# A change to a kernel

A Trainium2 kernel in Tile. Each change is traced through the code before it is run; then its result is given, and at the end why.

## The inputs

From the reference program:

~~~python
D_MODEL = 1024
BATCH = 1
SEQ = 1024
DEPTH = 1
GRID_W = 64
EPS = 1e-6
ATTN_HEADS = 8
ATTN_KV_HEADS = 2
ATTN_HEAD_DIM = 64
ATTN_WIDTH = ATTN_HEADS * ATTN_HEAD_DIM
KV_WIDTH = ATTN_KV_HEADS * ATTN_HEAD_DIM
Q_BLOCK = 128
ROPE_THETA = 10000.0
MLSTM_HEADS = 4
MLSTM_HEAD_DIM = 128
MLSTM_WIDTH = MLSTM_HEADS * MLSTM_HEAD_DIM
MLSTM_CHUNK = 64
CONV_WIDTH = 5
N_GATES = 4 * MLSTM_HEADS
FORGET_BIAS_LO = 3.0
FORGET_BIAS_HI = 6.0
MIX_WIDTH = ATTN_WIDTH + MLSTM_WIDTH
IN_PROJ_WIDTH = ATTN_WIDTH + 2 * KV_WIDTH + 4 * MLSTM_WIDTH + N_GATES
FFN_HIDDEN = 256 * ((8 * D_MODEL + 3 * 256 - 1) // (3 * 256))
HEAD_DIM = 64
MIX_WIDTH_2 = D_MODEL
FOX_HEADS = (MIX_WIDTH_2 // 2) // HEAD_DIM
SWA_Q_HEADS = (MIX_WIDTH_2 // 2) // HEAD_DIM
SWA_KV_HEADS = 2
SWA_GROUP = SWA_Q_HEADS // SWA_KV_HEADS
WINDOW = 128
RMS_EPS = 1e-6
FOX_W = FOX_HEADS * HEAD_DIM
SWA_W = SWA_Q_HEADS * HEAD_DIM
SWA_KV_W = SWA_KV_HEADS * HEAD_DIM
_drawn_inputs = setup_inputs
def setup_inputs(seed=0):
    out = dict(first_inputs(seed))
    for name, value in second_inputs(seed + 1).items():
        if name != "x":
            out[name + "_2"] = value
    return out
def setup_inputs(seed=0):
    import zlib
    import numpy as np
    out = dict(_drawn_inputs(seed))
    spreads = {}
    factors = {'norm_mix_g': 8.0,
     'q_norm_g': 8.0,
     'k_norm_g': 8.0,
     'conv_b': 200.0,
     'mlstm_norm_g': 33.208,
     'norm_ffn_g': 3.961,
     'final_norm_g': 8.108,
     'sinks_2': 64.0,
     'b_ada_2': 5.733,
     'g_pre_2': 3.399,
     'g_post_2': 13.622}
    for name, (base, spread) in spreads.items():
        noise = np.random.default_rng([zlib.crc32(name.encode()), seed]).standard_normal(out[name].shape)
        drawn = base * np.exp(spread * noise) if base else spread * noise
        out[name] = jnp.asarray(drawn.astype(out[name].dtype))
    for name, factor in factors.items():
        out[name] = (out[name] * factor).astype(out[name].dtype)
    return out
~~~

## The kernel

This version passes the check below. Parts that the changes do not touch are left out, as marked.

~~~python
import math
from contextlib import ExitStack
import numpy as np
import concourse.bass as bass
import concourse.tile as tile
from concourse import mybir
F32 = mybir.dt.float32
F32R = mybir.dt.float32r
BF16 = mybir.dt.bfloat16
I32 = mybir.dt.int32
AF = mybir.ActivationFunctionType
ALU = mybir.AluOpType
AX = mybir.AxisListType
PSUM = bass.MemoryType.PSUM
DRAM = bass.MemoryType.DRAM
P = 128
D = 1024
S = 1024
NT = S // P
NK = D // P
# ... lines 21 to 27 left out
class Kernel:
    def __init__(self, tc, ins, out):
        self.tc, self.nc, self.i, self.out = tc, tc.nc, ins, out
    def dbg(self, name, ap):
        if name in DIAG:
            self.nc.sync.dma_start(DIAG[name], ap)
    def pool(self, name, bufs=1, space=None, side=None):
        kw = {"name": name, "bufs": bufs}
        if space is not None:
            kw["space"] = space
        else:
            kw["side"] = side or "right"
            kw["reuse_waits"] = "tile"
        return self.tc.tile_pool(**kw)
    def raw(self):
        return self.wp.tile([P, 1056], F32, name="wr", tag="wr", bufs=2)
    def page(self, src, n, g=None, wide=False):
        nc = self.nc
        raw = self.raw()
        nc.sync.dma_start(raw[:, :n], src)
        if g is not None:
            nc.gpsimd.tensor_tensor(raw[:, :n], raw[:, :n], g[:, :n], op=ALU.mult)
        if wide:
            hi, lo = (self.w2.tile([P, 1056], F32R, name=x, tag=x, bufs=4) for x in ("vh", "vl"))
        else:
            hi, lo = (self.wp.tile([P, 1024], F32R, name=x, tag=x, bufs=2) for x in ("wh", "wl"))
        nc.scalar.activation(hi[:, :n], raw[:, :n], AF.Copy)
        nc.vector.tensor_sub(lo[:, :n], raw[:, :n], hi[:, :n].bitcast(F32))
        return hi, lo
    def split(self, hi, lo, src, scale=1.0):
        nc = self.nc
        nc.scalar.activation(hi, src, AF.Copy, scale=scale)
        if scale == 1.0:
            nc.vector.tensor_sub(lo, src, hi.bitcast(F32))
        else:
            nc.vector.scalar_tensor_tensor(lo, src, scale, hi.bitcast(F32), op0=ALU.mult, op1=ALU.subtract)
    def mm3(self, ps, l, r, first, last):
        mm = self.nc.tensor.matmul
# ... lines 66 to 77 stand in the diff
        nc.gpsimd.tensor_scalar(t, ss, scale, EPS, op0=ALU.mult, op1=ALU.add)
        nc.gpsimd.tensor_tensor(t, t, self.mhalf[:, 0:1].to_broadcast([P, n]), op=ALU.pow)
        return t
    def run(self):
        nc, tc = self.nc, self.tc
        with ExitStack() as st:
            e = st.enter_context
            self.cp = e(self.pool("const", side="left"))
            self.wp = e(self.pool("w", side="left"))
# ... lines 87 to 93 stand in the diff
            self.block2()
    def constants(self):
        nc, cp = self.nc, self.cp
# ... lines 97 to 123 left out
    def cond(self, name):
# ... lines 125 to 129 left out
    def mod_half(self, pool, cond, src, c0, wa=4):
# ... lines 131 to 140 left out
    def mod_col(self, pool, cond, src, j, bias, wa=4):
# ... lines 142 to 150 left out
    def mod_row(self, pool, cond, src, j, bias_src, wa=4):
        nc = self.nc
        d = self.dp.tile([1, D], F32, name=f"drow{j}_{src.tensor.name}")
        for h in range(2):
            c = slice(j * D + h * 512, j * D + (h + 1) * 512)
            acc = self.mod_half(pool, cond, src, c.start, wa)
            ps = self.psB()
            nc.tensor.matmul(ps[0:1, :], self.ones[:, 0:1], acc, start=True, stop=True)
            b = pool.tile([1, 512], F32, name="mb", tag="mb", bufs=1)
            nc.sync.dma_start(b, bias_src[0:1, c])
            nc.vector.tensor_add(b, ps[0:1, :], b)
            nc.sync.dma_start(d[:, h * 512:(h + 1) * 512], b)
        return d
# ... lines 164 to 169 left out
    def h_tiles(self, ks=range(NK), halves=range(2)):
        mk = lambda n: self.hp.tile([P, 512], F32R, name=n, tag="h", bufs=self.hbufs)
        return {(x, k): (mk(f"hh{x}{k}"), mk(f"hl{x}{k}")) for x in halves for k in ks}
    def sumsq(self, pool, x, scale=1.0):
        nc = self.nc
        junk = pool.tile([P, D], F32, name="junk", tag="junk", bufs=1)
        ss = pool.tile([P, 1], F32, name="ss", tag="ss", bufs=2)
        nc.scalar.activation(junk, x, AF.Square, accum_out=ss)
# ... lines 178 to 189 left out
    def proj_tok(self, hT, groups, t):
        c = slice(t % 4 * P, (t % 4 + 1) * P)
        for k in range(NK):
# ... lines 193 to 197 left out
            for ps, r in groups:
                mm(ps, l[1], r[k][0], start=False, stop=(k == NK - 1))
    def proj_T(self, hT, page, half, ps, width=P):
        for k in range(NK):
            s = slice(k * width, (k + 1) * width)
            self.mm3(ps, (page[0][:, s], page[1][:, s]), hT[half, k], k == 0, k == NK - 1)
    def pages_tok(self, src, per, width, wide=True):
        r = []
        for p in range(src.shape[0]):
            hi, lo = self.page(src[p], per * width, wide=wide)
            for q in range(per):
                s = slice(q * width, (q + 1) * width)
                r.append((hi[:, s], lo[:, s]))
        return r
    def block1(self):
        nc, i, dp = self.nc, self.i, self.dp
# ... lines 214 to 222 stand in the diff
            def norm(t):
                x = xs[t]
# ... lines 225 to 227 left out
                nc.vector.tensor_scalar(x, x, r[:, 0:1], None, op0=ALU.mult)
            sc1 = self.mod_col(p0, cond, i["w_ada"], 1, bada, 12)
            for t in range(4):
                norm(t)
            sh1 = self.mod_col(p0, cond, i["w_ada"], 0, bada, 12)
            G1 = self.gcol("norm_mix_g", sc1)
            self.to_hT(p0, xs[:4], 0, G1, sh1, hT)
            for t in range(4, 8):
# ... lines 236 to 265 stand in the diff
        v_d = self.dp.tile([4, P, NT, P], F32, name="v_d")
        gb = p.tile([P, NT, 16], F32, name="gb")
        gbias = p.tile([P, 16], F32, name="gbias")
        nc.sync.dma_start(gbias, i["gate_b"].to_broadcast([P, 16]))
        w = self.pages_tok(i["w_vg"], 2, 528)
        for t in range(NT):
            v = p.tile([P, 512], F32, name="ev", tag="ev", bufs=2)
            for half in range(2):
                ps = self.psC()
                c = slice(half * 264, (half + 1) * 264)
                self.proj_tok(hT, [(ps[:, :264], [(x[:, c], y[:, c]) for x, y in w])], t)
                m = 264 if half == 0 else 248
                nc.scalar.activation(v[:, c.start:c.start + m], ps[:, :m], AF.Copy)
# ... lines 279 to 285 stand in the diff
        ng = p.tile([P, 512], F32, name="ng")
        nc.sync.dma_start(ng, i["mlstm_norm_g"].to_broadcast([P, 512]))
        nc.vector.tensor_scalar(ng, ng, 0.5, None, op0=ALU.mult)
        w = self.pages_tok(i["w_o"], 2, 512)
        for t in range(NT):
            a = self.psC()
            self.proj_tok(hT, [(a, w)], t)
            og = p.tile([P, 512], F32, name="ev", tag="ev", bufs=2)
            nc.scalar.activation(og, a, AF.Tanh, scale=0.5)
# ... lines 295 to 322 stand in the diff
        a, z, z2 = t("lsa"), t("lsz"), t("lsq")
        nc.scalar.activation(a, x, AF.Abs)
        nc.scalar.activation(a, a, AF.Exp, scale=-1.0)
        nc.vector.tensor_scalar(z, a, 2.0, None, op0=ALU.add)
# ... lines 327 to 330 left out
        for j in range(15, 0, -2):
            nc.vector.tensor_mul(out, out, z2)
            nc.vector.tensor_scalar(out, out, 1.0 / j, None, op0=ALU.add)
        nc.vector.scalar_tensor_tensor(out, out, 2.0, z, op0=ALU.mult, op1=ALU.mult)
# ... lines 335 to 338 left out
    def mem_gates(self, p, gb):
        nc = self.nc
        t64 = lambda n: p.tile([P, 64], F32, name=n)
        gv = gb.rearrange("p c (d f h) -> p d c f h", d=2, f=2)
# ... lines 343 to 347 left out
        ps = self.psB()
# ... lines 349 to 357 left out
        for d in range(2):
# ... lines 359 to 374 left out
            for n, c in enumerate(order):
# ... lines 376 to 379 left out
                nc.vector.tensor_tensor_scan(r, zero[:, 0:1].to_broadcast([4, P]), r, mc[:, c:c + 1], op0=ALU.add, op1=ALU.max)
# ... lines 381 to 383 left out
            M = X[:, 0:S]
# ... lines 385 to 390 left out
        nc.scalar.activation(fl, fl, AF.Exp, scale=-1.0)
        mm = p.tile([P, 2, 4, 16], F32, name="mm")
        for d in range(2):
            for h in range(4):
                nc.sync.dma_start(mm[:, d, h, :], md[d][h:h + 1, S:S + 16].to_broadcast([P, 16]))
# ... lines 396 to 401 left out
                                 mm[:, d, :, 8:16].rearrange("p h c -> p c h"))
        nc.scalar.activation(ws, ws, AF.Exp)
# ... lines 404 to 415 stand in the diff
        st = T("st")
        for half in range(2):
            ps = self.psB()
            for c in range(4):
# ... lines 420 to 431 stand in the diff
            nc.scalar.activation(W, W, AF.Exp)
            nc.vector.tensor_mul(W, W, st)
            qw = Mb
            nc.gpsimd.tensor_tensor(qw, g["mm"][:, d, h, 0:8].unsqueeze(2).to_broadcast([P, NT, P]), Mb, op=ALU.subtract)
            nc.scalar.activation(qw, qw, AF.Exp)
            nc.vector.scalar_tensor_tensor(qw, q3, KS, qw, op0=ALU.mult, op1=ALU.mult)
            kw = T("kw")
            for half in range(2):
                ps = self.psB()
                for c in range(4):
                    nc.tensor.transpose(ps[:, c * P:(c + 1) * P], k3[:, half * 4 + c, :], self.ident)
                nc.vector.tensor_tensor(kw[:, half * 4:half * 4 + 4, :], ps.rearrange("p (c t) -> p c t", t=P),
                                        col("ws")[:, half * 4:half * 4 + 4].unsqueeze(2).to_broadcast([P, 4, P]), op=ALU.mult)
            order = list(range(NT)) if d == 0 else list(range(NT - 1, -1, -1))
            C = p.tile([P, NT, 129], F32, name="C", tag="C", bufs=1)
            for n in range(0, NT - 1, 3):
                ps = self.psB()
                cs = order[n:min(n + 3, NT - 1)]
                for x, c in enumerate(cs):
                    nc.tensor.matmul(ps[:, x * 129:(x + 1) * 129], kw[:, c, :], v1[:, c, :], start=True, stop=True)
                for x, c in enumerate(cs):
                    nx = order[n + x + 1]
                    if n + x == 0:
                        nc.vector.tensor_copy(C[:, nx, :], ps[:, 0:129])
                    else:
                        nc.vector.scalar_tensor_tensor(C[:, nx, :], C[:, c, :], g["dec"][:, d, h, c:c + 1],
                                                       ps[:, x * 129:(x + 1) * 129], op0=ALU.mult, op1=ALU.add)
            for n in range(0, NT, 3):
                cs = order[n:min(n + 3, NT)]
                ps = self.psB()
                for x, c in enumerate(cs):
                    o = ps[:, x * 129:(x + 1) * 129]
                    first = c == order[0]
                    nc.tensor.matmul(o, W[:, c, :], v1[:, c, :], start=True, stop=first)
                    if not first:
                        nc.tensor.matmul(o, qw[:, c, :], C[:, c, :], start=False, stop=True)
# ... lines 468 to 477 left out
                for x, c in enumerate(cs):
                    if d == 0:
                        nc.scalar.activation(hsum[:, c, :], psv[:, x, :P], AF.Copy, scale=den[:, x:x + 1])
                    else:
# ... lines 482 to 498 stand in the diff
                nc.tensor.transpose(ps[:, c * P:(c + 1) * P], hsum[:, half * 4 + c, :], self.ident)
            s = slice(half * 512, (half + 1) * 512)
            self.split(yh[:, s], yl[:, s], ps)
        ym = self.dp.tile([2, P, S], F32, name=f"ym_d{h}")
        nc.sync.dma_start(ym[0], yh.bitcast(F32))
        nc.sync.dma_start(ym[1], yl.bitcast(F32))
        self.dbg(f"ymem{h}", yh.bitcast(F32))
        return ym
    def rope_tile(self, p, ps, n, tab, r, half):
# ... lines 508 to 510 left out
        if r is not None:
            xn = p.tile([P, 512], F32, name="xn", bufs=2)
            nc.vector.tensor_tensor(v3(xn), v3(ps), r.unsqueeze(2).to_broadcast([P, n, 64]), op=ALU.mult)
        else:
            xn = p.tile([P, 512], F32, name="xn", bufs=2)
            nc.scalar.activation(xn[:, :w], ps[:, :w], AF.Copy)
        y = p.tile([P, 512], F32, name="yr", bufs=2)
        nc.vector.tensor_tensor(v3(y), v3(xn), tab[:, 0:1, :].to_broadcast([P, n, 64]), op=ALU.mult)
# ... lines 519 to 526 left out
    def q_stack(self, p, y, q_d, t, scale=1.0):
        nc = self.nc
        s = p.tile([P, 8, 2, 64], F32R, name="stk", bufs=2)
        self.split(s[:, :, 0, :], s[:, :, 1, :], y, scale)
        flat = s.rearrange("p h x d -> p (h x d)")
        for half in range(2):
            pt = self.psB()
            for c in range(4):
                hh = half * 4 + c
                nc.tensor.transpose(pt[:, c * P:(c + 1) * P].bitcast(F32R), flat[:, hh * P:(hh + 1) * P], self.identr)
            o = p.tile([P, 4, P], F32, name="qo", bufs=3)
            nc.scalar.activation(o, pt.rearrange("p (h t) -> p h t", t=P), AF.Copy)
            nc.sync.dma_start(q_d[half * 4:half * 4 + 4, :, t * P:(t + 1) * P].rearrange("h p t -> p h t"), o)
    def k_stack(self, p, y, k_d, t):
        nc = self.nc
        s = p.tile([P, 2, 2, 2, 64], F32R, name="stk2", bufs=2)
        self.split(s[:, :, 0, 0, :], s[:, :, 1, 0, :], y)
        nc.gpsimd.tensor_scalar(s[:, :, :, 1, :], s[:, :, :, 0, :].bitcast(F32), 1.0, 1.0, op0=ALU.mult, op1=ALU.mult)
        flat = s.rearrange("p j x y d -> p (j x y d)")
        pt = self.psB()
        for c in range(4):
            nc.tensor.transpose(pt[:, c * P:(c + 1) * P].bitcast(F32R), flat[:, c * P:(c + 1) * P], self.identr)
# ... lines 549 to 559 stand in the diff
                nc.sync.dma_start(t[:, 0, :], i[n].to_broadcast([P, 64]))
                t4 = t.rearrange("p x (a b c) -> p x a b c", b=2, c=16)
                nc.vector.tensor_copy(t4[:, 1], t4[:, 0, :, ::-1, :])
            nc.vector.tensor_scalar(gq, gq, QS, None, op0=ALU.mult)
            for which in range(2):
                w = self.pages_tok(i["w_q"], 2, 512) if which == 0 else self.pages_tok(i["w_kv"], 4, 256, False)
# ... lines 566 to 572 stand in the diff
                    ss = p.tile([P, 8], F32, name="ss8", bufs=2)
                    nc.vector.tensor_reduce(ss[:, :nh], sq[:, :n].rearrange("p (h d) -> p h d", d=64), axis=AX.X, op=ALU.add)
                    r = self.rstd(p, ss[:, :nh], nh, 1.0 / 64, f"a{which}")
                    tab = p.tile([P, 2, 64], F32, name="tab", bufs=2)
                    nc.sync.dma_start(tab, i["rope1"][t])
                    nc.gpsimd.tensor_tensor(tab, tab, gk if which else gq, op=ALU.mult)
                    y = self.rope_tile(p, ps, nh, tab, r, 16)
                    if which == 0:
# ... lines 581 to 597 stand in the diff
                    pt = self.pt_tiles(p, NT)
                    for u in range(2):
                        c = slice((qp * 2 + u) * P, (qp * 2 + u + 1) * P)
                        s = self.psA()
                        for half in range(2):
                            w = slice(half * 512, (half + 1) * 512)
                            nc.tensor.matmul(s[:, w], q[x][:, c], k[0][:, w], start=True, stop=False)
                            nc.tensor.matmul(s[:, w], q[x][:, c], k[1][:, w], start=False, stop=True)
                        nm = p.tile([P, 1], F32, name="nm", tag="nm", bufs=4)
                        nc.vector.tensor_reduce(nm, s, axis=AX.X, op=ALU.max, negate=True)
# ... lines 608 to 620 stand in the diff
        nc.sync.dma_start(pi_, i["positions_2"])
        pos = p.tile([P, NT], F32, name="pos")
# ... lines 623 to 627 left out
        nc.vector.tensor_tensor(ang, pos.unsqueeze(2).to_broadcast([P, NT, 32]), fr.unsqueeze(1).to_broadcast([P, NT, 32]), op=ALU.mult)
# ... lines 629 to 631 left out
        for q in range(4):
            u = 2.0 ** (math.floor(math.log2(rest)) - 6)
            parts.append(math.floor(rest / u) * u)
            rest -= parts[-1]
        parts.append(rest)
        big = 12582912.0
        for w in range(2):
            nc.vector.tensor_scalar(kk, ang, 1 / two_pi, 0.0 if w == 0 else 0.25, op0=ALU.mult, op1=ALU.add)
            nc.vector.tensor_scalar(kk, kk, big, big, op0=ALU.add, op1=ALU.subtract)
            for n, c in enumerate(parts):
                nc.vector.scalar_tensor_tensor(r, kk, -c, ang if n == 0 else r, op0=ALU.mult, op1=ALU.add)
            if w == 1:
                nc.vector.tensor_scalar(r, r, math.pi / 2, None, op0=ALU.add)
            nc.vector.tensor_scalar(r, r, 3.1415925, -3.1415925, op0=ALU.min, op1=ALU.max)
            if w == 0:
                nc.scalar.activation(tab[:, :, 1, 32:], r, AF.Sin)
                nc.vector.tensor_scalar(tab[:, :, 1, 0:32], tab[:, :, 1, 32:], -1.0, None, op0=ALU.mult)
# ... lines 649 to 651 left out
        self.rope2_d = self.dp.tile([NT, P, P], F32, name="rope2_d")
        nc.sync.dma_start(self.rope2_d.rearrange("t p n -> p t n"), tab.rearrange("p t x d -> p t (x d)"))
        self.dbg("rope2", tab)
    def load_r(self, p, ds, tag, bufs=2):
        r = []
        for x, d in enumerate(ds):
            t = p.tile([P, S], F32R, name=f"{tag}{x}", tag=tag, bufs=bufs)
            self.nc.gpsimd.dma_start(t, d.bitcast(F32R))
# ... lines 660 to 670 stand in the diff
        nc.gpsimd.tensor_scalar(pr[:, :w], pr[:, :w], sm[:, 0:1], 1.0, op0=ALU.mult, op1=ALU.mult)
        for k0 in range(0, n, 4):
            m = min(4, n - k0)
            ps = self.psB()
            for c in range(m):
                nc.tensor.transpose(ps[:, c * P:(c + 1) * P], pr[:, (k0 + c) * P:(k0 + c + 1) * P], self.ident)
            d = [x[k0 // 4][:, :m, u * P:(u + 1) * P] for x in pt]
            self.split(d[0], d[1], ps[:, :m * P].rearrange("p (c t) -> p c t", t=P))
    def pv(self, pt, n0, n1, V):
        nc = self.nc
        o = self.psB()
        for kt in range(n1):
            c = slice(0 if kt < n0 else P, 256)
            for x in range(2):
                nc.tensor.matmul(o[:, c], V(kt), pt[x][kt // 4][:, kt % 4, c], start=(kt == 0 and x == 0), stop=(kt == n1 - 1 and x == 1))
        return o
    def join(self, p, O):
        nc = self.nc
        f = p.tile([P, 256], F32, name="of", tag="of", bufs=2)
        nc.scalar.activation(f[0:64, :], O[0][64:128, :256], AF.Copy)
        nc.vector.tensor_add(f[0:64, :], O[0][0:64, :256], f[0:64, :])
        nc.scalar.activation(f[64:128, :], O[1][0:64, :256], AF.Copy)
        nc.vector.tensor_add(f[64:128, :], O[1][64:128, :256], f[64:128, :])
        return f
# ... lines 695 to 698 left out
    def out_groups(self, yT, src, post):
        mm = self.nc.tensor.matmul
        n = 0
        for ch in range(2):
            w = self.pages_tok(src[ch], 2, 512)
            for half in range(2):
                if n % 2 == 0:
# ... lines 706 to 712 stand in the diff
                        l = [x[:, t * P:(t + 1) * P] for x in yT[half, k]]
# ... lines 714 to 728 stand in the diff
        hT = {}
        with self.pool("o1") as p:
            g1 = self.row(p, g1_d, "g1")
            for t in range(NT):
                nc.sync.dma_start(self.x2[t], i["x"][t * P:(t + 1) * P, :])
            xh = []
            sc2 = self.mod_col(p, cond, i["w_ada"], 4, bada)
            sh2 = self.mod_col(p, cond, i["w_ada"], 3, bada)
            G2 = self.gcol("norm_ffn_g", sc2)
            def post(t, ch, ps):
                c = slice(ch * 512, (ch + 1) * 512)
                m = p.tile([P, 512], F32, name="mix", bufs=2)
                nc.vector.tensor_mul(m, ps, g1[:, c])
                x = self.x2[t]
                nc.vector.tensor_add(x[:, c], x[:, c], m)
                if ch == 1:
                    self.dbg(f"x2_{t}", x)
                    ss = self.sumsq(p, x)
                    r = self.rstd(p, ss, 1, 1.0 / D, "n")
                    n = p.tile([P, D], F32, name="xh", bufs=4)
                    nc.vector.tensor_scalar(n, x, r[:, 0:1], None, op0=ALU.mult)
                    xh.append(n)
                    if t % 4 == 3:
                        hT.update(self.h_tiles(halves=[t // 4]))
                        self.to_hT(p, xh[-4:], t // 4, G2, sh2, hT)
            self.out_groups(yT, i["w_out"], post)
        return hT
# ... lines 756 to 812 left out
    def block2(self):
        nc, i, dp = self.nc, self.i, self.dp
        x_d = dp.tile([NT, P, D], F32, name="x_d")
        self.left.close()
        V = self.left.enter_context(self.pool("v2", side="left")).tile([P, NT, 2, P], F32R, name="V2")
        hst = ExitStack()
        self.hp, self.hbufs = hst.enter_context(self.pool("h3", side="left")), 32
        hT = {}
        with self.pool("n2") as p:
# ... lines 822 to 824 left out
            for t in range(NT):
                x = self.x2[t]
                r = self.rstd(p, self.sumsq(p, x), 1, 1.0 / D, "n")
                nc.vector.scalar_tensor_tensor(x, x, r[:, 0:1], fg, op0=ALU.mult, op1=ALU.mult)
                nc.sync.dma_start(x_d[t], x)
                self.dbg(f"x4_{t}", x)
                r = self.rstd(p, self.sumsq(p, x), 1, 1.0 / D, "n")
                n = p.tile([P, D], F32, name="xh", bufs=4)
                nc.vector.tensor_scalar(n, x, r[:, 0:1], None, op0=ALU.mult)
                xh.append(n)
                if t % 4 == 3:
# ... lines 836 to 841 stand in the diff
        self.right.close()
        qf_d = dp.tile([8, P, S], F32, name="qf_d")
# ... lines 844 to 849 stand in the diff
            with self.pool("fox") as p:
                nb = p.tile([P, P], BF16, name="nband")
                nc.vector.tensor_scalar(nb, self.band[:, P:], -1.0, None, op0=ALU.mult)
                for hp in range(4):
                    self.proj_qkf(bg, hT, hp, qf_d, kf_d)
                    self.fox_pair(p, hp, nb, qf_d, kf_d, vf_d, c_d, of_d[hp])
                for c in range(8):
                    self.proj_z(bg, hT, c, z_d[c])
            hst.close()
            self.hp, self.hbufs = self.left.enter_context(self.pool("h4", side="left")), 32
            yT = {}
            with self.pool("swa") as p:
                self.swa(p, V, qs_d, ks_d, z_d, yT)
                for c in range(4):
                    o = p.tile([P, S], F32, name="go", bufs=2)
                    z = p.tile([P, S], F32, name="gz", bufs=2)
                    nc.sync.dma_start(o, of_d[c])
                    nc.sync.dma_start(z, z_d[c])
                    y = self.h_tiles(ks=[c])
                    yT.update(y)
                    nc.gpsimd.tensor_tensor(o, o, z, op=ALU.mult)
# ... lines 871 to 876 stand in the diff
        nc, i = self.nc, self.i
        vf_d = self.dp.tile([8, P, NT, P], F32, name="vf_d")
        c_d = self.dp.tile([8, S], F32, name="c_d")
# ... lines 880 to 883 left out
        for t in range(NT):
            ab = self.psA()
# ... lines 886 to 889 left out
            for x, ps in enumerate((a, b)):
                self.split(vs[:, 4 * x:4 * x + 4, 0:64], vs[:, 4 * x:4 * x + 4, 64:],
# ... lines 892 to 896 left out
        rows = p.tile([8, S], F32, name="frow")
        for half in range(2):
            ps = self.psB()
# ... lines 900 to 902 left out
            nc.scalar.activation(rows[:, half * 512:(half + 1) * 512], ps[0:8, :], AF.Copy)
        nc.vector.tensor_tensor_scan(rows, self.ones[0:8, 0:1].to_broadcast([8, S]), rows, 0.0, op0=ALU.mult, op1=ALU.add)
        nc.sync.dma_start(c_d, rows)
        self.dbg("cum", rows)
        return vf_d, c_d
    def qkv2(self, p, hT, V):
        nc, i = self.nc, self.i
        qs_d = self.dp.tile([8, P, S], F32, name="qs_d")
        ks_d = self.dp.tile([4, P, S], F32, name="ks_d")
        self.rope2_tables(p)
        for which in (1, 0):
# ... lines 914 to 920 stand in the diff
                y = self.rope_tile(p, ps, nh, tab, None, 32)
                if which == 0:
                    self.q_stack(p, y, qs_d, t, QS)
                else:
                    self.k_stack(p, y, ks_d, t)
                    self.split(V[:, t, :, 0:64], V[:, t, :, 64:128], ps[:, 128:256].rearrange("p (j d) -> p j d", d=64), 0.5)
        return qs_d, ks_d
    def proj_qkf(self, p, hT, hp, qf_d, kf_d):
        nc = self.nc
        for m in range(2):
            page = self.page(self.i["w_zqk"][8 + 2 * hp + m], 1024)
            for half in range(2):
                ps = self.psC()
                self.proj_T(hT, page, half, ps)
                cs = slice(half * 512, (half + 1) * 512)
                hi = p.tile([P, 512], F32R, name="shi", bufs=2)
                lo = p.tile([P, 512], F32R, name="slo", bufs=2)
                self.split(hi, lo, ps, -QS if m == 0 else 1.0)
                hf, lf = hi.bitcast(F32), lo.bitcast(F32)
                for x in range(2):
                    h = 2 * hp + x
                    r = slice(x * 64, (x + 1) * 64)
# ... lines 943 to 949 left out
    def proj_z(self, p, hT, c, dst):
        nc = self.nc
        page = self.page(self.i["w_zqk"][c], 1024)
        for half in range(2):
# ... lines 954 to 959 left out
    def fox_pair(self, p, hp, nb, qf_d, kf_d, vf_d, c_d, of_d):
# ... lines 961 to 972 left out
        for qp in range(4):
            O = []
            for x in range(2):
                pt = self.pt_tiles(p, 2 * qp + 2)
                for u in range(2):
# ... lines 978 to 982 left out
                    for k0 in range(0, w, 512):
                        ks = slice(k0, min(k0 + 512, w))
# ... lines 985 to 990 left out
                    nc.vector.tensor_tensor_reduce(out=sp[:, :w], in0=s[:, :w], in1=cb[x][:, :w], op0=ALU.add, op1=ALU.min,
                                                   scale=1.0, scalar=1e30, accum_out=nm)
# ... lines 993 to 1012 left out
    def swa_block(self, p, b, j, q, k, V, z, y, sk, nsk):
# ... lines 1014 to 1018 left out
        ks = slice((b - 1 + first) * P, (b + 1) * P)
# ... lines 1020 to 1029 left out
        pr = p.tile([P, 4, 256], F32, name="pr4", bufs=3)
# ... lines 1031 to 1039 left out
        for kt in range(n):
# ... lines 1041 to 1043 left out
            pt = [p.tile([P, 512], F32R, name=f"ps{a}", tag="pts", bufs=6) for a in range(2)]
# ... lines 1045 to 1081 left out
def arrays_of(v):
    A = np.ascontiguousarray
# ... lines 1084 to 1101 left out
    qk = chunks(w[:, 768:1792])
# ... lines 1103 to 1105 left out
    cw = np.concatenate([f["conv_w"][0], f["conv_b"]], 0).reshape(6, 8, P)
# ... lines 1107 to 1113 left out
    qa, ka, va, fa, za, qb, kb, vb, zb = (w[:, s[n]:s[n + 1]] for n in range(9))
    r["w_vf"] = tok(np.concatenate([va, fa], 1), 2)
# ... lines 1116 to 1118 left out
    r["w_zqk"] = A(np.concatenate([chunks(za), chunks(zb), np.stack([q, k], 1).reshape(8, P, D)], 0))
    r["positions_2"] = A(f["positions_2"].reshape(NT, P).T)
    t = np.arange(S)
    fr = (np.float32(10000.0) ** (-np.arange(0, 32, 2, dtype=np.float32) / np.float32(32))).astype(np.float32)
    tab = np.zeros((S, 2, 2, 2, 16), np.float32)
# ... lines 1124 to 1127 left out
    r["rope1"] = A(tab.reshape(NT, P, 2, 64))
    r["freq2"] = (np.float32(10000.0) ** (-np.arange(32, dtype=np.float32) / np.float32(32))).astype(np.float32).reshape(1, 32)
    return r
def kernel(**inputs):
    import concourse.bacc as _bacc
    import concourse.tile as _tile
    from concourse.bass_utils import run_bass_kernel_spmd as _run
    nc = _bacc.Bacc("TRN2", target_bir_lowering=False, num_devices=1)
    arrays, aps = {}, {}
    for name, a in arrays_of(inputs).items():
# ... lines 1138 to 1144 stand in the diff
~~~

## The check

Each version is built for the chip and then run in the instruction-level simulator with its race detector on. The run must end, and the outputs must be finite and agree with the reference within bounds. A version can fail by a data race, a semaphore race, a deadlock, NaN or inf, wrong values, a read of memory that it has not written, or a refusal by the build. The simulator fills memory that was never written with NaN and refuses most reads of bytes that still belong to an earlier tile. Tile gives a tile its slot at its first write; tiles of one tag take their slots in the order in which the code first writes them, while other ready work may be reordered; a deadlock over slots is found when the kernel is built. The race detector takes semaphore waits and drains, with what follows from them, as order. Queue order serves between TensorE's matmuls and transposes, except in the row-tile case below; on another engine it does not order a compute instruction's write after an earlier compute instruction's read, whatever the distance. It also counts as data races, when nothing orders them, two engines on one PSUM bank and 32-partition quadrant, reads included; two matmuls from different row tiles of one tiling mode into one bank and quadrant; and two Pool instructions in which different Q7 cores both read or both write the same 16 partitions, the cores being counted from each operand's start partition. A wait on an engine's compute instruction covers its earlier compute instructions. Most reads of SBUF or PSUM bytes last written under another tensor's name are refused, padding included.

## Change 1, to the kernel above

~~~diff
--- before.py
+++ after.py
@@ -66,12 +66,18 @@
         mm(ps, l[0], r[0], start=first, stop=False)
         mm(ps, l[0], r[1], start=False, stop=False)
         mm(ps, l[1], r[0], start=False, stop=last)
+    def banks(self, **n):
+        self.pst.close()
+        self.pn = n
+        self.pp = self.pst.enter_context(self.tc.tile_pool(name="ps_" + "".join(n), bufs=1, space=PSUM, reuse_waits="tile"))
+    def ps(self, tag):
+        return self.pp.tile([P, 1024 if tag == "A" else 512], F32, name="ps" + tag, tag=tag, bufs=self.pn[tag])
     def psA(self):
-        return self.pp.tile([P, 1024], F32, name="psA", tag="A", bufs=2)
+        return self.ps("A")
     def psB(self):
-        return self.pp.tile([P, 512], F32, name="psB", tag="B", bufs=3)
+        return self.ps("B")
     def psC(self):
-        return self.pp.tile([P, 512], F32, name="psC", tag="C", bufs=1)
+        return self.ps("C")
     def rstd(self, pool, ss, n, scale, tag):
         nc = self.nc
         t = pool.tile([P, n], F32, name=f"rs_{tag}", tag=f"rs_{tag}", bufs=2)
@@ -87,7 +93,8 @@
             self.left = e(ExitStack())
             self.right = e(ExitStack())
             self.w2 = self.right.enter_context(self.pool("w2"))
-            self.pp = e(self.pool("ps", space=PSUM))
+            self.pst = e(ExitStack())
+            self.banks(B=4, C=4)
             self.dp = e(self.pool("dram", space=DRAM))
             self.constants()
             self.block1()
@@ -214,9 +221,7 @@
         cond = self.cond("c")
         bada = self.cp.tile([P, 48], F32, name="bada")
         nc.sync.dma_start(bada, i["b_ada_c"])
-        V = self.left.enter_context(self.pool("v1", side="left")).tile([P, NT, 2, P], F32R, name="V1")
-        hst = ExitStack()
-        self.hp, self.hbufs = hst.enter_context(self.pool("h1", side="left")), 32
+        self.hp, self.hbufs = self.left.enter_context(self.pool("h1", side="left")), 32
         hT = self.h_tiles()
         with self.pool("p0") as p0:
             xs = [p0.tile([P, D], F32, name="x0", tag="x0", bufs=4) for t in range(NT)]
@@ -236,30 +241,30 @@
                 norm(t)
             self.to_hT(p0, xs[4:], 1, G1, sh1, hT)
         self.dbg("hT0", hT[0, 0][0].bitcast(F32))
-        with ExitStack() as st:
-            e = st.enter_context
-            bg = e(self.pool("bg1"))
-            q_d, k_d = self.qkv1(hT, V)
-            ap = e(self.pool("a1"))
-            ya_d = self.attn1(ap, V, q_d, k_d)
-            v_d, g = self.proj_vg(bg, hT)
-            cw = bg.tile([P, 8, 6], F32, name="cw")
+        with self.pool("a1p") as p:
+            g1_d = self.mod_row(p, cond, i["w_ada"], 2, i["b_ada"])
+            q_d, k_d, v1_d = self.qkv1(p, hT)
+        with self.pool("mem") as p:
+            v_d, gb = self.proj_vg(p, hT)
+            cw = p.tile([P, 8, 6], F32, name="cw")
             nc.sync.dma_start(cw, i["conv"])
             nc.vector.tensor_scalar(cw, cw, 0.5, None, op0=ALU.mult)
-            qk_d = [dp.tile([P, S], F32, name=f"qk_d{n}") for n in range(8)]
-            for n in range(2):
-                self.conv_chunk(bg, hT, cw, n, qk_d[n])
-            og_d = self.proj_o(bg, hT)
-            for n in range(2, 8):
-                self.conv_chunk(bg, hT, cw, n, qk_d[n])
-            hst.close()
+            qk = [self.conv_pair(p, hT, cw, 0)]
+            og_d = self.proj_o(p, hT)
+            g = self.mem_gates(p, gb)
             ym_d = []
-            with self.pool("mem", side="left") as p:
-                g1_d = self.mod_row(p, cond, i["w_ada"], 2, i["b_ada"])
-                for h in range(4):
-                    ym_d.append(self.mem_head(p, h, qk_d, v_d, og_d, g))
+            for h in range(4):
+                if h < 3:
+                    qk.append(self.conv_pair(p, hT, cw, h + 1))
+                ym_d.append(self.mem_head(p, h, qk[h], v_d, og_d, g))
         self.left.close()
-        hT = self.out1(ya_d + ym_d, g1_d, cond, bada)
+        self.hp, self.hbufs = self.left.enter_context(self.pool("h2", side="left")), 32
+        self.banks(A=2, B=4)
+        self.npt = 8
+        with self.pool("a1") as p:
+            yT = self.attn1(p, q_d, k_d, v1_d, ym_d)
+        self.banks(A=2, B=4)
+        hT = self.out1(yT, g1_d, cond, bada)
         self.ffn(hT, cond)
     def proj_vg(self, p, hT):
         nc, i = self.nc, self.i
@@ -279,7 +284,7 @@
                 if half:
                     nc.vector.tensor_add(gb[:, t, :], ps[:, 248:264], gbias)
             nc.sync.dma_start(v_d[:, :, t, :].rearrange("h p d -> p h d"), v.rearrange("p (h d) -> p h d", h=4))
-        return v_d, self.mem_gates(p, gb)
+        return v_d, gb
     def proj_o(self, p, hT):
         nc, i = self.nc, self.i
         og_d = self.dp.tile([4, P, NT, P], F32, name="og_d")
@@ -295,28 +300,28 @@
             nc.vector.scalar_tensor_tensor(og, og, 1.0, ng, op0=ALU.add, op1=ALU.mult)
             nc.sync.dma_start(og_d[:, :, t, :].rearrange("h p d -> p h d"), og.rearrange("p (h d) -> p h d", h=4))
         return og_d
-    def conv_chunk(self, p, hT, cw, n, dst):
-        nc = self.nc
-        page = self.page(self.i["w_qk"][n], 1024)
-        xp = p.tile([P, S + 4], F32, name="xp", tag="xp", bufs=1)
-        nc.vector.memset(xp[:, 0:2], 0.0)
-        nc.vector.memset(xp[:, S + 2:], 0.0)
-        for half in range(2):
-            ps = self.psC()
-            self.proj_T(hT, page, half, ps)
-            nc.scalar.activation(xp[:, 2 + half * 512:2 + (half + 1) * 512], ps, AF.Copy)
-        for half in range(2):
-            o = half * 512
-            y = p.tile([P, 512], F32, name="yc", tag="yc", bufs=1)
-            nc.scalar.activation(y, xp[:, o:o + 512], AF.Identity, scale=cw[:, n, 0:1], bias=cw[:, n, 5:6])
+    def conv_pair(self, p, hT, cw, h):
+        nc = self.nc
+        r = []
+        for n in (2 * h, 2 * h + 1):
+            page = self.page(self.i["w_qk"][n], 1024)
+            xp = p.tile([P, S + 4], F32, name="xp", tag="xp", bufs=1)
+            nc.vector.memset(xp[:, 0:2], 0.0)
+            nc.vector.memset(xp[:, S + 2:], 0.0)
+            for half in range(2):
+                ps = self.psC()
+                self.proj_T(hT, page, half, ps)
+                nc.scalar.activation(xp[:, 2 + half * 512:2 + (half + 1) * 512], ps, AF.Copy)
+            y = p.tile([P, S], F32, name="y" + "qk"[n % 2], bufs=2)
+            nc.scalar.activation(y, xp[:, 0:S], AF.Identity, scale=cw[:, n, 0:1], bias=cw[:, n, 5:6])
             for j in range(1, 5):
-                nc.vector.scalar_tensor_tensor(y, xp[:, o + j:o + j + 512], cw[:, n, j:j + 1], y, op0=ALU.mult, op1=ALU.add)
-            t = p.tile([P, 512], F32, name="ev", tag="ev", bufs=2)
+                nc.vector.scalar_tensor_tensor(y, xp[:, j:j + S], cw[:, n, j:j + 1], y, op0=ALU.mult, op1=ALU.add)
+            t = xp[:, 0:S]
             nc.scalar.activation(t, y, AF.Tanh)
             nc.vector.scalar_tensor_tensor(y, t, 1.0, y, op0=ALU.add, op1=ALU.mult)
-            nc.sync.dma_start(dst[:, o:o + 512], y)
-            if half == 0:
-                self.dbg(f"conv{n}", y)
+            self.dbg(f"conv{n}", y[:, :512])
+            r.append(y)
+        return r
     def log1p_exp_neg_abs(self, p, out, x, n, tag):
         nc = self.nc
         t = lambda name: p.tile([P, n], F32, name=f"{name}{tag}")
@@ -404,12 +409,10 @@
         for n, v in (("b", b), ("acol", a), ("fl", fl), ("ws", ws)):
             self.dbg("g_" + n, v)
         return {"a": a, "fl": fl, "ws": ws, "mm": mm, "dec": dec, "md": md}
-    def mem_head(self, p, h, qk_d, v_d, og_d, g):
+    def mem_head(self, p, h, qk, v_d, og_d, g):
         nc = self.nc
         T = lambda name, bufs=1: p.tile([P, NT, P], F32, name=name, tag=name, bufs=bufs)
-        q3, k3 = T("yq", 2), T("yk", 2)
-        nc.sync.dma_start(q3.rearrange("p c t -> p (c t)"), qk_d[2 * h])
-        nc.sync.dma_start(k3.rearrange("p c t -> p (c t)"), qk_d[2 * h + 1])
+        q3, k3 = (x.rearrange("p (c t) -> p c t", t=P) for x in qk)
         v1 = p.tile([P, NT, 129], F32, name="v1", tag="v1", bufs=2)
         nc.gpsimd.memset(v1[:, :, 128:129], 1.0)
         nc.sync.dma_start(v1[:, :, :P], v_d[h])
@@ -420,12 +423,12 @@
                 cc = half * 4 + c
                 nc.tensor.matmul(ps[:, c * P:(c + 1) * P], k3[:, cc, :], q3[:, cc, :], start=True, stop=True)
             nc.scalar.activation(st[:, half * 4:half * 4 + 4, :], ps.rearrange("p (c t) -> p c t", t=P), AF.Copy, scale=KS)
-        hsum = T("hsum")
+        hsum = T("hsum", 2)
         for d in range(2):
             col = lambda name: g[name].rearrange("p (d c h) -> p d c h", d=2, h=4)[:, d, :, h]
-            Mb = T("Mb")
+            Mb = T("Mb", 2)
             nc.sync.dma_start(Mb, g["md"][d][h:h + 1, 0:S].rearrange("o (c t) -> o c t", t=P).to_broadcast([P, NT, P]))
-            W = T("W")
+            W = T("W", 2)
             nc.gpsimd.tensor_tensor(W, col("a").unsqueeze(2).to_broadcast([P, NT, P]), Mb, op=ALU.subtract)
             nc.gpsimd.affine_select(out=W, in_=W, pattern=[[0, NT], [1 if d == 0 else -1, P]], compare_op=ALU.is_ge,
                                     fill=NEG, base=0, channel_multiplier=-1 if d == 0 else 1)
@@ -482,17 +485,17 @@
                         nc.vector.scalar_tensor_tensor(hsum[:, c, :], psv[:, x, :P], den[:, x:x + 1], hsum[:, c, :],
                                                        op0=ALU.mult, op1=ALU.add)
         self.dbg(f"hsum{h}", hsum)
-        og = p.tile([P, NT, P], F32, name="og", tag="kw", bufs=1)
+        og = p.tile([P, NT, P], F32, name="og", bufs=1)
         nc.sync.dma_start(og, og_d[h])
         ss = p.tile([P, NT], F32, name="mss", tag="mss", bufs=2)
-        junk = T("W")
+        junk = T("W", 2)
         for c in range(NT):
             nc.scalar.activation(junk[:, c, :], hsum[:, c, :], AF.Square, accum_out=ss[:, c:c + 1])
         r = self.rstd(p, ss, NT, 1.0 / P, "m")
         for c in range(NT):
             nc.vector.scalar_tensor_tensor(hsum[:, c, :], hsum[:, c, :], r[:, c:c + 1], og[:, c, :], op0=ALU.mult, op1=ALU.mult)
         yh = p.tile([P, S], F32R, name="yh", tag="st", bufs=1)
-        yl = p.tile([P, S], F32R, name="yl", tag="Mb", bufs=1)
+        yl = p.tile([P, S], F32R, name="yl", tag="Mb", bufs=2)
         for half in range(2):
             ps = self.psB()
             for c in range(4):
@@ -549,11 +552,12 @@
         o = p.tile([P, 4, P], F32, name="qo", bufs=3)
         nc.scalar.activation(o, pt.rearrange("p (h t) -> p h t", t=P), AF.Copy)
         nc.sync.dma_start(k_d[:, :, t * P:(t + 1) * P].rearrange("h p t -> p h t"), o)
-    def qkv1(self, hT, V):
+    def qkv1(self, p, hT):
         nc, i, dp = self.nc, self.i, self.dp
         q_d = dp.tile([8, P, S], F32, name="q_d")
         k_d = dp.tile([4, P, S], F32, name="k_d")
-        with self.pool("a1p") as p:
+        v_d = dp.tile([P, NT, 256], F32, name="v1_d")
+        if True:
             gq = p.tile([P, 2, 64], F32, name="gq")
             gk = p.tile([P, 2, 64], F32, name="gk")
             for t, n in ((gq, "q_norm_g"), (gk, "k_norm_g")):
@@ -566,7 +570,7 @@
                 nh = 8 if which == 0 else 2
                 n = nh * 64
                 for t in range(NT):
-                    ps = self.psB() if t % 2 else self.psC()
+                    ps = self.psC()
                     self.proj_tok(hT, [(ps if which == 0 else ps[:, :256], w)], t)
                     sq = p.tile([P, 512], F32, name="sq", bufs=2)
                     nc.scalar.activation(sq[:, :n], ps[:, :n], AF.Square)
@@ -581,17 +585,22 @@
                         self.q_stack(p, y, q_d, t)
                     else:
                         self.k_stack(p, y, k_d, t)
-                        self.split(V[:, t, :, 0:64], V[:, t, :, 64:128], ps[:, 128:256].rearrange("p (j d) -> p j d", d=64))
-        return q_d, k_d
-    def attn1(self, p, V, q_d, k_d):
-        nc = self.nc
-        ya_d = []
+                        v = p.tile([P, 2, P], F32R, name="va", bufs=2)
+                        self.split(v[:, :, 0:64], v[:, :, 64:128], ps[:, 128:256].rearrange("p (j d) -> p j d", d=64))
+                        nc.sync.dma_start(v_d[:, t, :], v.rearrange("p j d -> p (j d)").bitcast(F32))
+        return q_d, k_d, v_d
+    def attn1(self, p, q_d, k_d, v_d, ym_d):
+        nc = self.nc
+        V = p.tile([P, NT, 2, P], F32R, name="V1")
+        nc.gpsimd.dma_start(V.rearrange("p t j d -> p t (j d)"), v_d.bitcast(F32R))
+        yT = {}
         for hp in range(4):
             j = hp // 2
             if hp % 2 == 0:
-                k = self.load_r(p, [k_d[2 * j], k_d[2 * j + 1]], "k")
-            q = self.load_r(p, [q_d[2 * hp], q_d[2 * hp + 1]], "q")
-            ya_d.append(self.dp.tile([2, P, S], F32, name=f"ya_d{hp}"))
+                k = self.load_r(p, [k_d[2 * j], k_d[2 * j + 1]], "k", 2)
+            q = self.load_r(p, [q_d[2 * hp], q_d[2 * hp + 1]], "q", 4)
+            y = self.h_tiles(ks=[hp])
+            yT.update(y)
             for qp in range(4):
                 O = []
                 for x in range(2):
@@ -608,13 +617,17 @@
                         self.soft(p, s, nm, NT, u, pt)
                     O.append(self.pv(pt, NT, NT, lambda kt: V[:, kt, j, :]))
                 f = self.join(p, O)
-                y = [p.tile([P, 256], F32R, name=f"yo{x}", bufs=2) for x in range(2)]
-                self.split(y[0], y[1], f)
+                yy = y[qp // 2, hp]
+                c = slice(qp % 2 * 256, (qp % 2 + 1) * 256)
+                self.split(yy[0][:, c], yy[1][:, c], f)
+            self.dbg(f"yT{hp}", y[0, hp][0][:, :256].bitcast(F32))
+        for h in range(4):
+            y = self.h_tiles(ks=[4 + h])
+            yT.update(y)
+            for half in range(2):
                 for x in range(2):
-                    nc.sync.dma_start(ya_d[hp][x][:, qp * 256:(qp + 1) * 256], y[x].bitcast(F32))
-                if qp == 0:
-                    self.dbg(f"yT{hp}", y[0].bitcast(F32))
-        return ya_d
+                    nc.gpsimd.dma_start(y[half, 4 + h][x], ym_d[h][x][:, half * 512:(half + 1) * 512].bitcast(F32R))
+        return yT
     def rope2_tables(self, p):
         nc, i = self.nc, self.i
         pi_ = p.tile([P, NT], I32, name="pos_i")
@@ -660,11 +673,11 @@
             r.append(t)
         return r
     def pt_tiles(self, p, n):
-        return [[p.tile([P, 4, 256], F32R, name=f"pt{x}", tag="pt", bufs=6) for k in range(0, n, 4)] for x in range(2)]
+        return [[p.tile([P, 4, 256], F32R, name=f"pt{x}", tag="pt", bufs=self.npt) for k in range(0, n, 4)] for x in range(2)]
     def soft(self, p, s, nm, n, u, pt, scale=1.0):
         nc = self.nc
         w = n * P
-        pr = s if scale < 0 else p.tile([P, S], F32, name="pr", tag="pr", bufs=2)
+        pr = s if scale < 0 else p.tile([P, S], F32, name="pr", tag="pr", bufs=3)
         sm = p.tile([P, 1], F32, name="sm", tag="sm", bufs=4)
         nc.scalar.activation(pr[:, :w], s[:, :w], AF.Exp, bias=nm[:, 0:1], scale=scale, accum_out=sm)
         nc.vector.reciprocal(sm, sm)
@@ -706,7 +719,7 @@
                     a, b = self.psA(), self.psA()
                     ps = [a[:, :512], a[:, 512:], b[:, :512], b[:, 512:]]
                 else:
-                    ps = [self.psB(), self.psB(), self.psB(), self.psC()]
+                    ps = [self.psB() for _ in range(4)]
                 n += 1
                 for k in range(NK):
                     for t in range(4):
@@ -714,15 +727,8 @@
                         self.mm3(ps[t], l, w[k], k == 0, k == NK - 1)
                 for t in range(4):
                     post(half * 4 + t, ch, ps[t])
-    def out1(self, y_d, g1_d, cond, bada):
+    def out1(self, yT, g1_d, cond, bada):
         nc, i = self.nc, self.i
-        self.hp, self.hbufs = self.left.enter_context(self.pool("h2", side="left")), 32
-        yT = {}
-        for half in range(2):
-            for k in range(NK):
-                yT.update(self.h_tiles(ks=[k], halves=[half]))
-                for x in range(2):
-                    nc.gpsimd.dma_start(yT[half, k][x], y_d[k][x][:, half * 512:(half + 1) * 512].bitcast(F32R))
         self.xst = ExitStack()
         xp = self.xst.enter_context(self.pool("x2"))
         self.x2 = [xp.tile([P, D], F32, name=f"x2_{t}") for t in range(NT)]
@@ -836,6 +842,7 @@
                     hT.update(self.h_tiles(halves=[t // 4]))
                     self.to_hT(p, xh[-4:], t // 4, G, self.sh_b, hT)
         self.xst.close()
+        self.banks(A=1, B=4, C=2)
         with self.pool("b2p") as p:
             vf_d, c_d = self.proj_vf(p, hT)
             qs_d, ks_d = self.qkv2(p, hT, V)
@@ -844,6 +851,8 @@
         kf_d = dp.tile([8, 2, P, S], F32, name="kf_d")
         of_d = [dp.tile([P, S], F32, name=f"of_d{c}") for c in range(4)]
         z_d = [dp.tile([P, S], F32, name=f"z_d{c}") for c in range(8)]
+        self.npt = 6
+        self.banks(A=2, B=3, C=1)
         with ExitStack() as st:
             e = st.enter_context
             bg = e(self.pool("bg2"))
@@ -871,6 +880,7 @@
                     for half in range(2):
                         self.split(y[half, c][0], y[half, c][1], o[:, half * 512:(half + 1) * 512])
                     self.dbg(f"fox{c}", y[0, c][0].bitcast(F32))
+        self.banks(A=2, B=4)
         self.w2 = self.right.enter_context(self.pool("w2b"))
         self.out2(yT, x_d)
     def proj_vf(self, p, hT):
@@ -914,7 +924,7 @@
             w = self.pages_tok(i["w_qs"], 2, 512) if which == 0 else self.pages_tok(i["w_kvs"], 4, 256, False)
             nh = 8 if which == 0 else 2
             for t in range(NT):
-                ps = self.psB() if t % 2 else self.psC()
+                ps = self.psC()
                 self.proj_tok(hT, [(ps if which == 0 else ps[:, :256], w)], t)
                 tab = p.tile([P, 2, 64], F32, name="tab", bufs=2)
                 nc.sync.dma_start(tab.rearrange("p x d -> p (x d)"), self.rope2_d[t])
@@ -1138,7 +1148,7 @@
         arrays[f"in_{name}_dram"] = a
         aps[name] = nc.dram_tensor(f"in_{name}_dram", a.shape, mybir.dt.from_np(a.dtype), kind="ExternalInput").ap()
     out = nc.dram_tensor("out_0_dram", (S, D), F32, kind="ExternalOutput").ap()
-    with _tile.TileContext(nc) as tc:
+    with _tile.TileContext(nc, schedule_with_timeline_sim=True) as tc:
         Kernel(tc, aps, out).run()
     r = _run(nc, [arrays], core_ids=[0])
     return r.results[0]["out_0_dram"].reshape(1, S, D)
~~~

### Trace

1. Hunks in order.
 - `banks`/`ps`: one PSUM pool per phase, tags A (2 banks), B and C (1 bank each), counts from `self.pn`.
 - `run`: starts with `banks(B=4, C=4)`.
 - `block1`: V1 pool gone from the left side, h1 held in `self.left`. New order is a1p (mod_row, qkv1), mem (vg, conv pairs, o, gates, heads), then h2, then a1.
 - `proj_vg` returns gb.
 - `conv_pair` replaces `conv_chunk` and keeps yq/yk in SBUF.
 - `mem_head`: hsum, Mb, W get 2 slots and og its own tag.
 - `qkv1`: all projections on psC, V through DRAM `v1_d`.
 - `attn1`: reloads V, writes yT in h tiles, q 4 slots.
 - `pt_tiles` uses `self.npt`; pr gets 3 slots.
 - `out_groups` uses four psB; `out1` takes yT.
 - `block2`: three bank switches; `qkv2` uses psC.
 - TileContext gets `schedule_with_timeline_sim=True`.

2. Bank counts. `B=4, C=4` is 8. `A=2, B=4` is 2·2+4 = 8. `A=1, B=4, C=2` is 2+4+2 = 8. `A=2, B=3, C=1` is 4+3+1 = 8. The Trainium skill's PSUM page gives 8 banks of 2 KiB per partition, so each phase fits exactly.

3. Does a phase request a tag missing from `self.pn` (a KeyError at build)? Phase one: `mod_row` uses psB, qkv1 psC with psB stacks, proj_vg/proj_o/conv psC, mem_head psB. Attn1 uses psA for `s` and psB in `soft` and `pv`. Out_groups uses psA, psB. B2p: proj_vf psA, psB; qkv2 psC, psB. Fox: proj_qkf psC. The bodies of to_hT, mod_half, ffn and out2 are left out, so their tags are not visible; no printed line asks for an absent one.

4. PSUM liveness. In attn1 each x calls `pv`, so two psB tiles live until `join`; `soft` takes one more: 3 of 4. Out_groups, half 1, takes four psB, each drained by `post`. When `n % 2 == 0` two psA tiles give four banks: 2 of 2. With A=1, `ab = self.psA()` is one tile per t; the next t waits for its readers, which come earlier in the code. No cycle there.

5. Pool nesting. Left: const, w, then h1; the mem pool is on the right above w2 and closes before `self.left.close()`. Then h2 enters left and a1 goes right and closes before x2 enters. Last-in order holds on both sides.

6. Slots in mem. Calls are pair0, proj_o, gates, pair1, head0, pair2, head1, pair3, head2, head3. yq has 2 slots: pair0 and pair1 live, pair2 waits for head0's readers, already emitted. The names `"y" + "qk"[n % 2]` act as tags, as `x2_{t}` with one buffer each requires; yq and yk do not share. Mb per head: d=0, d=1, then yl, over 2 slots; yl waits for the d=0 `qw` matmuls, earlier. W: d=0, d=1, junk, likewise. yh takes st's only slot after the d=1 `tensor_mul(W, W, st)`.

7. conv_pair bounds. xp has 1028 columns: 0:2 and 1026:1028 are zeroed, 2:1026 written by two Copies. Reads at j=4 are 4:1028. All are written first. `t = xp[:, 0:S]` is overwritten by Tanh after the tap reads; it is the same tile, so the write waits on them. Then y = (tanh(y)+1)·y with cw halved, the old arithmetic at width 1024. In mem_head, `x.rearrange("p (c t) -> p c t", t=P)` equals the layout that the DRAM round trip gave.

8. Space in mem, bytes per partition. h1 is 32·2048 = 65536; w2 is 8·4224 = 33792; w is 8448+16384 = 24832; together 124160. Mem: gb 512, gbias 64, ev 4096, cw 192, xp 4160 (its slot also holds the row tile `X`), yq/yk 16384, ng 2048, v1 8256 (2·4128), st 4096, hsum 8192, Mb 8192, W 8192, kw 4096, C 4128, og 4096 = 76704. Total is 200864 of about 212,800, leaving about 12,000 for constants, gate tiles and small ones.

9. The gate and constant tiles are left out, but the passing version bounds them. It held 124160 + V1 8192, a1 (pt 24576, pr 8192, k and q 16384, of 2048, yo 4096 = 55296) and bg1 (ev 4096, gb/gbias 576, xp 4160, yc 2048, ng 2048, cw 192 = 13120), total 200768, leaving about 12,100 for the same constants and gates plus nm and sm (8 small slots, 256 at 32 bytes each). So constants and gates are at most about 11,800. The new mem adds mss, rs_m and the den tiles, a few hundred bytes, so 11.8 to 11.9 KB remains. It fits unless the old version was nearly full.

10. Space in a1: h2 65536, w 24832, w2 33792, V 8192, k 8192, q 16384, pt 8·4096 = 32768, pr 12288, of 2048 = 204032, plus 256 small: about 8,500 left for constants. The bound of about 11,800 includes the gates, with mm 512; constants likely come to about 7.3 KB or less. It likely fits. In block2, fox's `soft` with scale below 0 takes `pr = s`, though its call is left out; if so, pr's third slot costs nothing there.

11. V through DRAM. `v[:, :, 0:64]` is hi and `64:128` lo; `v_d[:, t, :]` receives (j d) = 256 columns. The load fills `V` as p t (j d), and `V[:, kt, j, :]` reads the same 128 columns. The DMA is F32R to F32R, no cast, through gpsimd. All eight t are written in the `which == 1` pass. The DRAM tile carries the dependency.

12. h slots across out1. yT uses 4·4 + 4·4 = 32 slots, now ordered per k with both halves, where the removed loop wrote half 0 first. At ch 1, t=3, `h_tiles(halves=[0])` needs 16 slots. Must they be slots of half 1 tiles, whose last matmuls come later and need psB? The half 0 tiles, 16 of them, had their last matmuls in the ch 1 half 0 group already emitted. Slots come from the free pool at first write, so those 16 serve whatever their position. A strictly rotating choice would hang; Tile's description is a free pool.

13. yT contents: for hp, qp = 0..3 map to half `qp // 2`, columns `qp % 2 * 256`; last trip is half 1, 256:512. Mlstm goes to k = 4..7, matching the old `ya_d + ym_d` order. Every byte is written before out_groups.

14. Bank reuse between pools: a new A tile covers two former one-bank tiles. `reuse_waits="tile"` asks for waits per tile, and Tile generates them; the Trainium skill does not say how. The timeline-sim option alters the order only, and dependencies still bind.

15. Weighing: no printed line gives a certain fault. The riskiest points are the h slot order in out1, closed by the free-pool allocation, and the mem space, closed by the bound of about 12,100 bytes. Hidden psA/psC users remain a residual risk. The forecast is that it passes.

Verdict before the run: it passes the check (chance of passing: 70 in 100).

### Result

The version passed the check.

## Why change 1 passed

A near version was refused by the build:

~~~text
ValueError: Not enough space for pool "a1" with 98.25 kb per partition, max_allocated=0 in MemoryType.SB. There was 82.6875 kb per partition left
  Pool allocated at kernel.py:264
  line 1152, in kernel: Kernel(tc, aps, out).run()
  line 89, in run: with ExitStack() as st:
~~~

From that version to this one:

~~~diff
--- before.py
+++ after.py
@@ -261,5 +261,5 @@
         self.hp, self.hbufs = self.left.enter_context(self.pool("h2", side="left")), 32
         self.banks(A=2, B=4)
-        self.npt = 10
+        self.npt = 8
         with self.pool("a1") as p:
             yT = self.attn1(p, q_d, k_d, v1_d, ym_d)
@@ -571,5 +571,5 @@
                 n = nh * 64
                 for t in range(NT):
-                    ps = self.psB()
+                    ps = self.psC()
                     self.proj_tok(hT, [(ps if which == 0 else ps[:, :256], w)], t)
                     sq = p.tile([P, 512], F32, name="sq", bufs=2)
@@ -598,5 +598,5 @@
             j = hp // 2
             if hp % 2 == 0:
-                k = self.load_r(p, [k_d[2 * j], k_d[2 * j + 1]], "k", 4)
+                k = self.load_r(p, [k_d[2 * j], k_d[2 * j + 1]], "k", 2)
             q = self.load_r(p, [q_d[2 * hp], q_d[2 * hp + 1]], "q", 4)
             y = self.h_tiles(ks=[hp])
@@ -678,5 +678,5 @@
         nc = self.nc
         w = n * P
-        pr = s if scale < 0 else p.tile([P, S], F32, name="pr", tag="pr", bufs=4)
+        pr = s if scale < 0 else p.tile([P, S], F32, name="pr", tag="pr", bufs=3)
         sm = p.tile([P, 1], F32, name="sm", tag="sm", bufs=4)
         nc.scalar.activation(pr[:, :w], s[:, :w], AF.Exp, bias=nm[:, 0:1], scale=scale, accum_out=sm)
@@ -925,5 +925,5 @@
             nh = 8 if which == 0 else 2
             for t in range(NT):
-                ps = self.psB()
+                ps = self.psC()
                 self.proj_tok(hT, [(ps if which == 0 else ps[:, :256], w)], t)
                 tab = p.tile([P, 2, 64], F32, name="tab", bufs=2)
@@ -1149,5 +1149,5 @@
         aps[name] = nc.dram_tensor(f"in_{name}_dram", a.shape, mybir.dt.from_np(a.dtype), kind="ExternalInput").ap()
     out = nc.dram_tensor("out_0_dram", (S, D), F32, kind="ExternalOutput").ap()
-    with _tile.TileContext(nc) as tc:
+    with _tile.TileContext(nc, schedule_with_timeline_sim=True) as tc:
         Kernel(tc, aps, out).run()
     r = _run(nc, [arrays], core_ids=[0])
~~~

The tightest place that a run measured is the SBUF space of pool "a1". It now holds `V1` beside 32 h tiles while `w` and `w2` stay open. Per partition: `V1` 8192, `k` 2 slots 8192, `q` 4 slots 16384, `pt` 8 slots 32768, `pr` 3 slots 12288, `of` 2048, `nm` and `sm` 256 in all. That is 80128 bytes, or 78.25 KB.

The near version was refused: pool "a1" wanted 98.25 kb, with 82.6875 kb left. Three differing lines account for all of the excess: `self.npt = 10` adds 8 KB, `"k", 4` adds 8 KB, and `bufs=4` on `pr` adds 4 KB. 98.25 − 20 = 78.25, which leaves 4.4375 KB free. `self.npt = 8`, `"k", 2` and `bufs=3` therefore keep this pool inside the space. The psB/psC and timeline-sim differences do not enter the message.

The rule comes from the message: a pool must fit in what the open pools leave. It agrees with the skill's roughly 208 KiB usable: less 84672, about 128,200 is open, of which 124160 is h2, `w` and `w2`, so the constants take about 4,000.

The trace in hindsight. Step 10 decided it: its 204032 plus 256, less the 124160 of h2, `w` and `w2`, gives the 78.25 KB derived above for a1. The constants, bounded there at "about 7.3 KB or less" from left-out lines, are about 4,000 bytes.

Two false steps, both harmless. Step 4: "soft takes one more: 3 of 4". The second `pv` reads what `soft` wrote, so within one `qp` only 2 psB tiles must be held at once. Step 11: "F32R to F32R, no cast". The Trainium skill's DMA page says that a float32r source is read as float32, so a float32r destination always casts, and that a cast needs a DMA issued from GpSimd; the load of `V` is issued with `nc.gpsimd.dma_start`, so it is allowed.

Step 12's "free pool" choice rests on builder behaviour; the pass settles that no slot deadlock arises. Step 3's tags in left-out bodies are settled too, as the build found none missing. Step 9's mem fit is confirmed, though its margin is not printed. Step 10's fox `pr` remark rests on a left-out call.

To carry over. When a change adds slots to a pool and keeps more tiles resident beside it, sum every tag's slots times bytes per partition with all pools open at that moment, and compare with the roughly 208 KiB usable on trn2.
